# A change to a kernel

A Trainium2 kernel in Tile. Each change is traced through the code before it is run; then its result is given, and at the end why.

## The inputs

From the reference program:

~~~python
D_MODEL = 1024
BATCH = 1
SEQ = 512
DEPTH = 2
HEAD_DIM = 64
FOX_HEADS = 8
NSA_HEADS = 8
NSA_KV_HEADS = 2
NSA_GROUP = NSA_HEADS // NSA_KV_HEADS
CMP_BLOCK = 32
CMP_STRIDE = 16
CMP_HIDDEN = 4 * HEAD_DIM
SEL_BLOCK = 64
SEL_TOPK = 16
WINDOW = 512
Q_BLOCK = 128
ROPE_THETA = 500000.0
ROPE_DIM = HEAD_DIM // 4
D_FF = 4 * D_MODEL
RMS_EPS = 1e-6
FORGET_BIAS_INIT = 3.0
FORCE_SCORE = 1e6
NEG_BIG = -1e30
FOX_W = FOX_HEADS * HEAD_DIM
NSA_W = NSA_HEADS * HEAD_DIM
KV_W = NSA_KV_HEADS * HEAD_DIM
SPLITS = (FOX_W, FOX_W, FOX_W, FOX_HEADS, NSA_W, 6 * KV_W, 3 * NSA_HEADS, D_MODEL, D_MODEL)
D_IN = sum(SPLITS)
kernel_name = 'hybrid_fox_nsa_block'
_drawn_inputs = setup_inputs
def setup_inputs(seed: int = 0) -> dict:
    key = jax.random.key(seed)
    ks = jax.random.split(key, 17)
    f32 = jnp.float32
    nrm = lambda k, shape, fan_in: jax.random.normal(k, shape, f32) * fan_in ** -0.5
    return {
        'x': jax.random.normal(ks[0], (BATCH, SEQ, D_MODEL), f32),
        'norm_mix': 1.0 + 0.02 * jax.random.normal(ks[1], (DEPTH, D_MODEL), f32),
        'w_in': nrm(ks[2], (DEPTH, D_MODEL, D_IN), D_MODEL),
        'b_forget': FORGET_BIAS_INIT + 0.1 * jax.random.normal(ks[3], (DEPTH, FOX_HEADS), f32),
        'cmp_pos': 0.02 * jax.random.normal(ks[4], (DEPTH, 2, CMP_BLOCK, HEAD_DIM), f32),
        'cmp_w1': nrm(ks[5], (DEPTH, 2, CMP_BLOCK * HEAD_DIM, CMP_HIDDEN), CMP_BLOCK * HEAD_DIM),
        'cmp_b1': 0.02 * jax.random.normal(ks[6], (DEPTH, 2, CMP_HIDDEN), f32),
        'cmp_w2': nrm(ks[7], (DEPTH, 2, CMP_HIDDEN, HEAD_DIM), CMP_HIDDEN),
        'cmp_b2': 0.02 * jax.random.normal(ks[8], (DEPTH, 2, HEAD_DIM), f32),
        'w_o_fox': nrm(ks[9], (DEPTH, FOX_W, D_MODEL), FOX_W),
        'w_o_nsa': nrm(ks[10], (DEPTH, NSA_W, D_MODEL), NSA_W),
        'w_out': nrm(ks[11], (DEPTH, D_MODEL, D_MODEL), D_MODEL),
        'norm_mlp': 1.0 + 0.02 * jax.random.normal(ks[12], (DEPTH, D_MODEL), f32),
        'w_up': nrm(ks[13], (DEPTH, D_MODEL, D_FF), D_MODEL),
        'w_down': 0.5 * nrm(ks[14], (DEPTH, D_FF, D_MODEL), D_FF),
        'norm_final': 1.0 + 0.02 * jax.random.normal(ks[15], (D_MODEL,), f32),
    }
def setup_inputs(seed=0):
    import zlib
    import numpy as np
    out = dict(_drawn_inputs(seed))
    spreads = {}
    factors = {'norm_mix': 6.233,
     'b_forget': 3.511,
     'cmp_pos': 8.0,
     'cmp_b1': 8.0,
     'cmp_b2': 7.141,
     'norm_mlp': 3.565,
     'norm_final': 2.855}
    for name, (base, spread) in spreads.items():
        noise = np.random.default_rng([zlib.crc32(name.encode()), seed]).standard_normal(out[name].shape)
        drawn = base * np.exp(spread * noise) if base else spread * noise
        out[name] = __import__('jax').numpy.asarray(drawn.astype(out[name].dtype))
    for name, factor in factors.items():
        out[name] = (out[name] * factor).astype(out[name].dtype)
    return out
~~~

## The kernel

This version passes the check below. Parts that the changes do not touch are left out, as marked.

~~~python
from collections import deque
from contextlib import ExitStack
import numpy as np
import concourse.bacc as bacc
import concourse.bass as bass
import concourse.tile as tile
from concourse import mybir
from concourse.bass_utils import run_bass_kernel_spmd
F32 = mybir.dt.float32
F32R = mybir.dt.float32r
AF = mybir.ActivationFunctionType
OP = mybir.AluOpType
# ... lines 13 to 15 left out
T = 512
KT = D // 128
NB = T // 128
# ... lines 19 to 66 left out
def layout(a):
    d = {}
    d["xT"] = np.ascontiguousarray(a["x"].reshape(T, D).T.reshape(KT, 128, T))
    wb, wva, wg2, wo, wout, wup, wdn, wds, w1, small = ([] for _ in range(10))
# ... lines 71 to 111 left out
        small.append(np.concatenate([s[n] for n in COLS], axis=1))
# ... lines 113 to 121 left out
    cq, sq = rope_tables(np.arange(T))
    d["rope"] = np.ascontiguousarray(np.stack([cq, sq], axis=1))
    return d
def run(*gens):
    for g in gens:
        for _ in g:
            pass
class Body:
# ... lines 130 to 133 left out
        self.sb = P("sb", 1)
        self.ps = P("ps", 2, space=bass.MemoryType.PSUM)
        self.dp = P("dp", 1, space=bass.MemoryType.DRAM)
    BUFS = dict(raw=2, wh=2, wl=2, uh=8, ul=8, oh=8, ol=8, va=4, kd=2, q2=3, vn=1, e=2, t2=12, tmp=3,
                hl=1, r=1, crs=2, sx=3, small=1, cc=1, s4=6, big=1, kcz=1, g4=2)
    def t(self, tag, shape, dt=F32, name=None):
        return self.sb.tile(shape, dt, name=name or tag, tag=tag, bufs=self.BUFS[tag])
    def p(self, tag):
        return self.ps.tile([128, 512], F32, name="ps_" + tag, tag=tag, bufs=2)
# ... lines 143 to 149 left out
    def convert(self):
        nc = self.nc
        if not self.loaded:
            self.fetch()
        if not self.loaded:
            return
        raw, src, n = self.loaded.popleft()
        if self.spots:
            h, lo = self.spots.popleft()
        else:
            h = self.t("wh", [128, 1024], F32R)
            lo = self.t("wl", [128, 1024], F32R)
        nc.scalar.copy(h[:, :n], raw[:, :n])
        nc.vector.tensor_tensor(lo[:, :n], raw[:, :n], h[:, :n].bitcast(F32), op=OP.subtract)
        self.split.append((h, lo, src, n))
        self.fetch()
    def weights(self, src, n=1024):
        if not self.split:
            self.convert()
        h, lo, s, m = self.split.popleft()
# ... lines 170 to 174 left out
    spots = ()
    raws = deque()
    def gemm(self, ps, w, k0, xs, ks=8, start=True, stop=True):
        h, lo = w
# ... lines 179 to 190 left out
    def block(self, src, xs, done, tag="mm"):
        w = self.weights(src)
        ps = self.p(tag)
        yield from self.gemm(ps, w, 0, xs)
        done(ps)
    def make_u(self, x, g, k):
        nc = self.nc
        h = self.t("uh", [128, T], F32R)
        lo = self.t("ul", [128, T], F32R)
        nc.scalar.activation(h, x, AF.Copy, scale=g[:, k:k + 1])
        nc.vector.scalar_tensor_tensor(lo, x, g[:, k:k + 1], h.bitcast(F32), op0=OP.mult, op1=OP.subtract)
        return h, lo
    def sumsq(self, x, acc, last=False):
        nc = self.nc
        n = x.shape[-1]
        s = self.t("tmp", [128, T], name="sq")[:, :n]
        nc.scalar.activation(s, x, AF.Square)
        if not acc:
            self.sums = 0
            return [s]
        if last == "apart":
            return acc + [s]
        self.sums += 1
        if self.sums == 6:
            self.table(AF.Sqrt, s)
        o = acc[0]
        nc.vector.tensor_tensor(o, o, s, op=OP.add)
        return [o]
    def table(self, f, after):
        self.nc.scalar.activation(self.t("s4", [128, 1], name="warm"), after[:, :1], f)
    def rstd(self, acc, tags=("O", "O"), wait=iter(()), exp=True, copy=True):
        nc = self.nc
        n = acc[0].shape[-1] // 128
        ps = self.p(tags[0])
# ... lines 225 to 238 left out
        for _ in range(2):
            next(wait, None)
        ps = self.p(tags[1])[:, :128 * n]
# ... lines 242 to 246 left out
        R = self.t("r", [128, T], name="R")[:, :128 * n]
        nc.scalar.copy(R, ps)
        return R, rc
    def token_proj(self, srcs, n, banks, u):
        mm = self.nc.tensor.matmul
        for c in range(4):
            first = len(srcs[c]) == 2
            parts = []
            for j in range(2):
                if len(u) <= 2 * c + j:
                    self.first_u(u, 2 * c + j)
                if first:
                    h, lo = self.weights(srcs[c][j], n)
                    parts.append((h[:, :n], lo[:, :n]))
            if not first:
                h, lo = self.weights(srcs[c][0], 2 * n)
# ... lines 263 to 265 left out
            for j in range(2):
                uh, ul = u[2 * c + j]
                h, lo = parts[j]
                first, last = c == 0 and j == 0, c == 3 and j == 1
# ... lines 270 to 290 left out
    def hilo(self, x, scale):
        nc = self.nc
        hl = self.t("hl", [128, 2, T], F32R)
# ... lines 294 to 296 left out
    def k_pair(self, x, fox=None):
        hl = self.hilo(x, 1.0)
        kd = self.t("kd", [128, 2, 2, T], F32R)
        for e in range(2):
            for f in range(2):
                self.nc.sync.dma_start(kd[f * 64:(f + 1) * 64, e].bitcast(F32),
                                         hl[e * 64:(e + 1) * 64].bitcast(F32))
            if fox is not None:
# ... lines 305 to 307 left out
    def q_pair(self, x, fox=False):
        hl = self.hilo(x, 0.125)
        q2 = self.t("q2", [128, 2, T], F32R)
        for e in range(2):
            for f in range(2):
                self.nc.sync.dma_start(q2[f * 64:(f + 1) * 64, e].bitcast(F32),
                                         hl[e * 64:(e + 1) * 64, f].bitcast(F32))
# ... lines 315 to 317 left out
        for e in range(2):
# ... lines 319 to 321 left out
            self.nc.sync.dma_start(t[:64].bitcast(F32), hl[e * 64:(e + 1) * 64, 0].bitcast(F32))
            qx.append(t)
        return q2, qx
    def scores(self, u):
# ... lines 326 to 330 left out
        for i in range(NB):
            n = 128 * (i + 1)
            w = max(n, 256)
            ps = self.p("S")
# ... lines 335 to 341 left out
            nc.vector.tensor_tensor_reduce(e, ps[:, :n], self.mask[:, T - n:], -1.0, BIG, OP.add, OP.min, mx)
            nc.scalar.activation(e, e, AF.Exp, bias=mx, scale=-1.0, accum_out=sm[:, i:i + 1])
# ... lines 344 to 349 left out
        for i in range(NB):
            e = u["E"][i]
            if "gate" in u:
                nc.vector.tensor_scalar(e, e, r[:, i:i + 1], None, op0=OP.mult)
            else:
                nc.scalar.activation(e, e, AF.Copy, scale=r[:, i:i + 1])
    def transposes(self, u):
# ... lines 357 to 359 left out
        for g in range(3):
            ps = self.p("PT")
            if g < 2:
                todo = [(i, g) for i in range(g, NB)]
            else:
                todo = [(3, 3), (2, 2), (3, 2)]
            for j, (i, b) in enumerate(todo):
                nc.tensor.transpose(ps[:, j * 128:(j + 1) * 128], E[i][:, b * 128:(b + 1) * 128], self.ident)
            n = 128 * len(todo)
            h = self.t("t2", [128, T], F32R, name="pth")
            lo = self.t("t2", [128, T], F32R, name="ptl")
            nc.scalar.copy(h[:, :n], ps[:, :n])
            nc.vector.tensor_sub(lo[:, :n], ps[:, :n], h[:, :n].bitcast(F32))
            u["pt"].append((h, lo))
            yield
    def values(self, u):
        nc = self.nc
        if u.get("first", True):
            u["O"][0] = self.p("O")
        O = u["O"][0]
        first = u.get("first", True)
        pt = u["pt"]
        last = u.get("last", True)
        todo = [(0, 0, 0, 512), (1, 1, 0, 384), (2, 2, 128, 256), (3, 2, 0, 128)]
        for b, g, o, n in todo:
            v = u["v"](b)
            for f in range(2):
                nc.tensor.matmul(O[:, T - n:], v, pt[g][f][:, o:o + n],
                                 start=first and b == 0 and f == 0, stop=last and b == 3 and f == 1)
            yield
        if "after" in u:
            u["after"]()
    def out_half(self, O, o, e):
        nc = self.nc
        t = self.t("tmp", [128, T])
        s, f = slice(64 * e, 64 * e + 64), slice(64 * (1 - e), 64 * (1 - e) + 64)
        nc.scalar.copy(t[s], O[f])
        nc.vector.tensor_add(o[s], O[s], t[s])
    def out_pair(self, o):
        nc = self.nc
        h = self.t("oh", [128, T], F32R)
        lo = self.t("ol", [128, T], F32R)
        nc.scalar.copy(h, o)
        nc.vector.tensor_sub(lo, o, h.bitcast(F32))
        return h, lo
    def attend(self, units, fill, rate):
        n = len(units)
        owed = 0.0
        for t in range(n + 2):
            gens = []
            if t < n:
                while not units[t]["ready"]():
                    next(fill)
# ... lines 413 to 415 left out
            if t >= 2:
                gens.append(self.values(units[t - 2]))
            while gens:
                for g in list(gens):
                    try:
                        next(g)
                    except StopIteration:
                        gens.remove(g)
                owed += rate
                while owed >= 1.0:
                    owed -= 1.0
                    next(fill, None)
        run(fill)
    def compress(self, kc, vc, small, l):
        nc, a = self.nc, self.a
        A = []
        for x, pos in ((kc, "pos_k"), (vc, "pos_v")):
            t = [self.t("t2", [128, 8, 2, 32], name="ca") for _ in range(2)]
            v = x.rearrange("p (n j r) -> p r j n", j=8, r=2)
            for half in range(2):
                nc.vector.memset(t[half][:, :, 1, 31], 0.0)
                o = OFF[pos] + 8 * half
                nc.vector.tensor_copy(t[half][:, :, 0, 31], small[:, o:o + 8])
                for h in range(2):
                    for r in range(2):
                        copy = nc.scalar.copy if half else nc.vector.tensor_copy
                        copy(t[half][r * 64:(r + 1) * 64, :, h, :31], v[h * 64:(h + 1) * 64, r, :, half:half + 31])
                yield
            A.append(t)
        hp = self.p("O")
        loaded = deque()
# ... lines 447 to 453 left out
        for c in range(0, 8, 2):
# ... lines 455 to 458 left out
            w = [loaded.popleft() for _ in range(4)]
            for j in (3, 2, 1, 0):
                jj = 2 * c + j
                for i in (1, 0):
                    nc.tensor.matmul(hp[64 * i:64 * i + 64, :256], A[i][jj // 8][:, jj % 8],
# ... lines 464 to 468 left out
        nc.scalar.copy(h, hp[:, :256])
        pt = self.p("S")
# ... lines 471 to 479 left out
        nc.vector.tensor_scalar(x3, x3, 0.044715, 1.0, op0=OP.mult, op1=OP.add)
        nc.vector.tensor_mul(x3, x3, g)
        nc.scalar.activation(x3, x3, AF.Tanh, scale=float(np.sqrt(2.0 / np.pi)))
        G = self.t("tmp", [128, 4, 64], name="G")
        nc.vector.scalar_tensor_tensor(G, x3, 1.0, g, op0=OP.add, op1=OP.mult)
# ... lines 485 to 491 left out
        ps = self.p("S")
# ... lines 493 to 501 left out
        nc.scalar.activation(k, ps[:, :64], AF.Identity, bias=small[:, OFF["b2k"]:OFF["b2k"] + 1], scale=0.5)
# ... lines 503 to 508 left out
        nc.scalar.copy(self.kcz[:, :, 0, 96:128], k2)
# ... lines 510 to 512 left out
        for hk in range(2):
            nc.vector.scalar_tensor_tensor(v[:, hk], pv[:, hk * 64:hk * 64 + 64], 0.5, b2v, op0=OP.mult, op1=OP.add)
        for k in range(4):
            s = slice(32 * k, 32 * k + 32)
            z = self.vz[s, :, k % 2]
            nc.scalar.copy(z[:, :, :64], v[s])
            nc.vector.tensor_sub(z[:, :, 64:], v[s], z[:, :, :64].bitcast(F32))
    def cmp_probs(self, hk, q2):
        nc = self.nc
        sc = self.p("S")
# ... lines 523 to 528 left out
        nc.scalar.copy(s, sc)
        pt = self.p("PT")
        for b in range(NB):
            sl = slice(b * 128, (b + 1) * 128)
# ... lines 533 to 546 left out
        nc.vector.tensor_reduce(z, x3, AX.X, OP.add)
# ... lines 548 to 553 left out
        pt = self.p("PT")
        for b in range(NB):
            sl = slice(b * 128, (b + 1) * 128)
            nc.tensor.transpose(pt[:, sl], x[:, sl], self.ident)
        self.pc[hk] = []
        for f in range(2):
            c = self.t("t2", [128, T], F32R, name="cp")
            s, o = (slice(64 * e, 64 * e + 64) for e in (f, 1 - f))
            nc.scalar.copy(c[s], pt[s])
# ... lines 563 to 581 left out
    def forget(self, z):
        nc = self.nc
        f = [self.t("s32", [128, 32], name="f") for _ in range(5)]
        e, s, s2, p, m = f
        nc.vector.scalar_tensor_tensor(e, z, -1.0, z, op0=OP.mult, op1=OP.min)
        nc.scalar.activation(e, e, AF.Exp)
        nc.vector.tensor_scalar(s, e, 2.0, None, op0=OP.add)
# ... lines 589 to 591 left out
        nc.vector.tensor_scalar(p, s2, 1.0 / 15, None, op0=OP.mult)
        for c in (13, 11, 9, 7, 5, 3):
            nc.vector.scalar_tensor_tensor(p, p, 1.0 / c, s2, op0=OP.add, op1=OP.mult)
        nc.vector.scalar_tensor_tensor(p, p, 1.0, s, op0=OP.add, op1=OP.mult)
        nc.vector.tensor_scalar(m, z, 0.0, None, op0=OP.min)
        nc.vector.scalar_tensor_tensor(p, p, 2.0, m, op0=OP.mult, op1=OP.subtract)
        ps = self.p("S")
        for b in range(NB):
            lg = p[:, b * 8:(b + 1) * 8]
            s = slice(b * 128, (b + 1) * 128)
# ... lines 602 to 604 left out
        nc.scalar.copy(self.CC[0:8], ps[:8])
        nc.vector.tensor_sub(self.CC[32:40], ps[:8], self.CC[0:8].bitcast(F32))
    BUFS.update(th=1, s32=5, gates=1, z=1)
    def bank(self):
        return self.p(self.turn_tag())
    def turn_tag(self):
        self.turn += 1
        return ("mm", "S", "PT", "O")[self.turn % 4]
    turn = -1
    def order(self, l):
# ... lines 615 to 617 left out
        for c in range(4):
            s = a["wva"][l, c]
# ... lines 620 to 632 left out
                yield wb[14 + m // 2], 1024
        yield from ((wb[24 + m], 1024) for m in range(8))
        yield from ((wo[1][m], 1024) for m in range(4))
        yield from ((flat(a["wout"][l, m]), 1024) for m in range(8))
        yield from ((flat(a["wup"][l, j]), 1024) for j in range(self.PLAIN))
        yield from ((flat(a["wdn"][l, m]), 1024) for m in range(8))
        yield None
        if l + 1 < L:
            yield from ((a["wdt"][m], 1024, "e") for m in range(2))
        else:
            yield from ((flat(a["wde"][m]), 1024, *(("e",) if m < 2 else ())) for m in range(8))
# ... lines 644 to 656 stand in the diff
        run(g)
        small = self.small
        g2 = [self.p(t) for t in ("mm", "mm", "O", "O")]
        g = self.token_proj([[a["wg2"][l, c].rearrange("p j m -> p (j m)")] for c in range(4)], 288, g2, u)
        VF = []
        for b in range(NB):
            v = self.t("va", [128, 8, 128], F32R, name="vf")
            pv = va[b].rearrange("p (h d) -> p h d", h=8)
            nc.scalar.activation(v[:, :, :64], pv, AF.Copy, scale=rc[:, b:b + 1])
            nc.vector.scalar_tensor_tensor(v[:, :, 64:], pv, rc[:, b:b + 1], v[:, :, :64].bitcast(F32),
                                           op0=OP.mult, op1=OP.subtract)
            VF.append(v)
        run(g)
# ... lines 670 to 673 left out
        nc.vector.tensor_scalar(rch, rc, 0.5, None, op0=OP.mult)
        for b in range(NB):
            pv = g2[b][:, :256].rearrange("p (h d) -> p h d", h=4)
            r = rc[:, b:b + 1]
            nc.vector.scalar_tensor_tensor(z[:, b], g2[b][:, 256:264], r, small[:, OFF["bf"]:OFF["bf"] + 8],
                                           op0=OP.mult, op1=OP.add)
            nc.scalar.activation(th[:, b], g2[b][:, 264:288], AF.Tanh, scale=rch[:, b:b + 1])
            nc.scalar.activation(VN[:, b, :, :64], pv, AF.Copy, scale=r)
            nc.vector.scalar_tensor_tensor(VN[:, b, :, 64:], pv, r, VN[:, b, :, :64].bitcast(F32),
                                           op0=OP.mult, op1=OP.subtract)
        self.gates = gt = self.t("gates", [128, NB, 3, 8])
        nc.vector.tensor_scalar(gt, th.rearrange("p b (h c) -> p b c h", c=3), 0.5, 0.5, op0=OP.mult, op1=OP.add)
        for b in range(NB):
            nc.vector.tensor_scalar(gt[:, b, 0], gt[:, b, 0], self.const("rowv")[:, b:b + 1], None, op0=OP.mult)
        self.CRS = self.t("crs", [128, 2, T])
        nc.sync.dma_start(self.CRS, a["rope"])
        for i in range(2):
            nc.vector.tensor_tensor(self.CRS[:, i], self.CRS[:, i], R, op=OP.mult)
        self.forget(z.rearrange("p b h -> p (b h)"))
        st = {}
        def proj(i, key, fn, tag="mm"):
            def done(ps):
                st[key] = fn(ps)
            return self.block(wb[i], u, done, tag)
        def fox_unit(h):
            p, e = divmod(h, 2)
            un = dict(q=lambda: st["qa", p][0][:, e], qx=lambda: st["qa", p][1][e], k=lambda: st["ka", p][:, e], O=[None],
                      ready=lambda: ("qa", p) in st and ("ka", p) in st,
                      v=lambda b: VF[b][:, h])
            def after():
                if e == 0:
                    st["oa", p] = self.t("tmp2", [128, T], name="o")
                self.out_half(un["O"][0], st["oa", p], e)
                if e == 1:
                    st["oa", p] = self.out_pair(st["oa", p])
            un["after"] = after
# ... lines 710 to 715 left out
        def cmp_gen(hk):
            yield from self.cmp_probs(hk, [st.get(("qb", p)) for p in range(4)])
        def fill1():
# ... lines 719 to 722 left out
            rest = chain(fox_proj(2), fox_proj(3), proj(10, "ks", lambda ps: self.k_pair(self.roped(ps))),
                         qproj(0), qproj(1))
            yield from alternate(c, rest)
            yield from proj(11, "kw", lambda ps: self.k_pair(self.roped(ps)))
        self.pc = {}
        run(fox_proj(0, ("PT", "PT")))
        self.attend([fox_unit(h) for h in range(8)], fill1(), self.FOX_FILL)
        MA = [self.t("va", [128, 2, T], name="ma") for _ in range(4)]
        ya = [st["oa", p] for p in range(4)]
        def nsa_units(h):
# ... lines 733 to 735 left out
            def after():
                nc.tensor.matmul(O[0], self.vz[:, hk, r % 2], self.pc[hk][r // 2], start=False, stop=True)
                if e == 0:
                    st["ob", p] = self.t("tmp2", [128, T], name="o")
                self.out_half(O[0], st["ob", p], e)
                if e == 1:
                    st["ob", p] = self.out_pair(st["ob", p])
            q = lambda: st["qb", p][:, e]
            ready = lambda: ("qb", p) in st and "ks" in st
            a_ = dict(ready=ready, q=q, k=lambda: st["ks"][:, hk], O=O, v=lambda b: VN[:, b, hk], last=False,
                      gate=lambda: gt[:, :, 1, h])
            b_ = dict(ready=lambda: hk in self.pc and "kw" in st, q=q, k=lambda: st["kw"][:, hk], O=O, v=lambda b: VN[:, b, 2 + hk], first=False, last=False,
                      gate=lambda: gt[:, :, 2, h], after=after)
            return [a_, b_]
        def half(kind, m, w):
            xs = ya if kind == 0 else yb
            ps = self.p("mm")
            yield from self.gemm(ps, w, 4 * (m % 2), xs, ks=4)
            st["y"] = ps
        def gate_tanh(ps, tag="tmp"):
            s = self.t(tag, [128, T], name="gate")
            nc.vector.tensor_mul(s, ps, R)
            nc.scalar.activation(s, s, AF.Tanh, scale=0.5)
            return s
        def gated(m0):
# ... lines 761 to 763 left out
            for m in (m0, m0 + 1):
                yield from half(0, m, w)
                nc.vector.scalar_tensor_tensor(MA[m // 2][:, m % 2], st["ga", m], 1.0, st["y"],
                                               op0=OP.add, op1=OP.mult)
# ... lines 768 to 783 left out
        def mix():
            y = MA[len(mixed) // 2][:, len(mixed) % 2]
            h = self.t("oh", [128, T], F32R)
            lo = self.t("ol", [128, T], F32R)
            nc.scalar.activation(h, y, AF.Copy, scale=0.5)
            nc.vector.scalar_tensor_tensor(lo, y, 0.5, h.bitcast(F32), op0=OP.mult, op1=OP.subtract)
            mixed.append((h, lo))
        for m in range(8):
            if m % 2 == 0:
                w = self.weights(a["wo"][l, 1, m // 2].rearrange("p i c -> p (i c)"))
            run(half(1, m, w))
            t, y = st["gb", m], MA[m // 2][:, m % 2]
            nc.vector.scalar_tensor_tensor(t, t, 1.0, st["y"], op0=OP.add, op1=OP.mult)
# ... lines 797 to 801 left out
        x = [self.t("t2", [128, T], name="x") for _ in range(KT)]
        for k in range(KT):
            nc.scalar.dma_start(x[k], self.x_src[k])
        acc = []
        gm = self.gain[:, 16 * l + 8:16 * l + 16]
        u = []
        for m in range(8):
            ps = self.bank()
            w = self.weights(a["wout"][l, m].rearrange("p k c -> p (k c)"))
            run(self.gemm(ps, w, 0, mixed))
            nc.vector.tensor_add(x[m], x[m], ps)
            u.append(self.make_u(x[m], gm, m))
            acc = self.sumsq(x[m], acc, m == 7)
        return self.mlp(l, x, u, acc, gm)
    PLAIN = 8
    def mlp(self, l, x, u, acc, gm):
        nc, a = self.nc, self.a
        S = Pairs(self, l, x, gm)
        c4 = lambda: self.t("crs", [128, 2, T], name="c")
# ... lines 821 to 833 stand in the diff
        def act(ps, half):
            c = half[0][:, half[1]]
# ... lines 836 to 842 stand in the diff
            ps = self.bank()
            w = self.weights(a["wup"][l, j].rearrange("p k c -> p (k c)"))
            run(self.gemm(ps, w, 0, u))
            if j % 2 == 0:
                c = c4()
            pend.append((ps, (c, j % 2)))
            if j == 0:
                continue
            if R is None:
                R, _ = self.rstd(acc, (self.turn_tag(), self.turn_tag()))
                prep = S.prepare(R)
            for p in pend:
                act(*p)
            pend = []
            next(prep, None)
            next(prep, None)
        def downs():
            for m in range(8):
                ps = self.bank()
                w = self.weights(a["wdn"][l, m].rearrange("p k c -> p (k c)"))
# ... lines 863 to 868 stand in the diff
            chunks.append(S.chunk(3, 3))
        conv = S.convert(0)
        for i in range(40):
            next(D)
            if i % 5 in (0, 4):
                for _ in range(4):
                    next(prep, None)
            if i == 32:
                S.load(1)
            if i % 5 == 2 and i > 10:
                next(conv, None)
                if i > 20:
# ... lines 881 to 921 stand in the diff
                if m % 4 == 0:
# ... lines 923 to 937 stand in the diff
        n = T // 2
        spots = []
        for _ in range(2):
            t = self.t("kd", [128, 2, 1024], F32R, name="wkd")
            spots.append((t[:, 0], t[:, 1]))
        for tag in ("va", "va", "q2"):
            spots.append(tuple(self.t(tag, [128, 1024], F32R, name="w" + tag) for _ in range(2)))
        t = self.t("vn", [128, 2, 1024], F32R, name="wvn")
        spots.append((t[:, 0], t[:, 1]))
        spots = deque(spots)
        self.spots = spots
        ws = []
        xs = [[(h[:, s], lo[:, s]) for h, lo in acts] for s in (slice(0, n), slice(n, T))]
        def weigh():
            ws.append(self.weights(wdn[len(ws)].rearrange("p k c -> p (k c)")))
        def products(f, m):
            if f == 0 and m:
                weigh()
            ps = self.bank()[:, :n]
            if f == 0 and m == 0:
                weigh()
                yield from self.gemm(ps, ws[0], 0, xs[f][:7], ks=7, stop=False)
                p1 = self.bank()[:, :n]
                weigh()
                yield from self.gemm(p1, ws[1], 0, xs[f][:7], ks=7, stop=False)
                yield from self.gemm(ps, ws[0], 7, xs[f][7:], ks=1, start=False)
                add(f, 0, ps)
                yield from self.gemm(p1, ws[1], 7, xs[f][7:], ks=1, start=False)
                add(f, 1, p1)
            else:
                yield from self.gemm(ps, ws[m], 0, xs[f])
                add(f, m, ps)
        def add(f, m, ps):
            xm = x[m][:, f * n:(f + 1) * n]
            nc.vector.tensor_add(xm, xm, ps)
            acc[f] = self.sumsq(xm, acc[f], m == 7 and ("sum", "apart")[f])
            nc.scalar.activation(xm, xm, AF.Copy, scale=self.gain[:, 32 + m:33 + m])
        def out(f, wait):
            R, _ = self.rstd(acc[f], (self.turn_tag(), self.turn_tag()), wait=wait, exp=False, copy=f == 0)
            for k, w in ((0, 1), (1, 1), (2, 2), (4, 2), (6, 2)):
                y = self.t("t2", [128, 2, n], name="y")[:, :w]
                for j in range(w):
                    eng = nc.gpsimd if f == 0 and k + j in (0, 3, 5, 7) else nc.vector
                    eng.tensor_tensor(y[:, j], x[k + j][:, f * n:(f + 1) * n], R, op=OP.mult)
                nc.sync.dma_start(a["yT"][f, :, k:k + w], y)
        acc = [[], []]
        run(chain(*[products(0, m) for m in (0, 2, 3, 4, 5, 6, 7)]))
        rest = chain(*[products(1, m) for m in range(8)])
        for _ in range(6):
            next(rest)
        out(0, rest)
        run(rest)
# ... lines 990 to 998 left out
    def first_u(self, u, k):
# ... lines 1000 to 1002 left out
        self.acc = self.sumsq(x, self.acc, k == KT - 1)
    def go(self):
# ... lines 1005 to 1011 left out
        ps = self.p("PT")
        for _ in range(self.WARM):
# ... lines 1014 to 1016 left out
        self.xs = [self.dp.tile([128, T], F32, name=f"xs{k}") for k in range(KT)]
        self.x_src = [a["xT"][k] for k in range(KT)]
        self.acc, u = [], []
        self.plan = deque(x for l in range(L) for x in self.order(l))
        self.loaded, self.split = deque(), deque()
        self.raws = deque(("e", "e"))
        for l in range(L):
            u = self.layer(l, u)
            self.x_src = self.xs
class Pairs:
    def __init__(self, body, l, x, gm):
        self.b, self.nc, self.l, self.x, self.gm = body, body.nc, l, x, gm
# ... lines 1029 to 1035 stand in the diff
        up(4)
        for c, gs in ((0, (5, 6, 7, 8)), (1, (9, 10, 11, 12))):
            for g in gs:
                up(g)
            for i in range(4):
                self.src.append((wds[c, 2 * i + 1], wds[c, 2 * i], 4))
        for g in (13, 14, 15):
            up(g)
        if l + 1 < L:
            for i in range(4):
                self.src.append((body.a["wd3"][2 * i + 1], body.a["wd3"][2 * i], 3))
    def prepare(self, R):
        b, nc = self.b, self.nc
        t12h, t12l = (b.t("kd", [128, 2, 4, 256], F32R, name="t12") for _ in range(2))
        t34h = b.t("vn", [128, 2, 4, 256], F32R, name="t34")
        one = lambda tag: b.t(tag, [128, 4, 256], F32R, name="b_" + tag)
        t3l, t4l, h11, l11 = (one("va") for _ in range(4))
        h21, l21, h22 = (one("q2") for _ in range(3))
        l22 = one("hl")
        xs = [(h11, l11), (t12h[:, 0], t12l[:, 0]), (t12h[:, 1], t12l[:, 1]), (t34h[:, 1], t4l),
              (t34h[:, 0], t3l), (h21, l21), (h22, l22)]
        self.xs = [[(h[:, p], lo[:, p]) for p in range(4)] for h, lo in xs]
        V = nc.vector
        for p in range(4):
            q = []
            for i in (p, p + 4):
                t = b.t("t2", [128, T], name="bs")
                V.scalar_tensor_tensor(t, self.x[i], self.gm[:, i:i + 1], R, op0=OP.mult, op1=OP.mult)
                q.append(t)
                yield
            (b11, b12), (b21, b22) = ((t[:, :256], t[:, 256:]) for t in q)
            t12, t34 = (b.t("t2", [128, 2, 256], name="ts") for _ in range(2))
            V.tensor_tensor(t12[:, 0], b12, b11, op=OP.subtract)
            V.tensor_tensor(t12[:, 1], b22, t12[:, 0], op=OP.subtract)
            yield
            V.tensor_tensor(t34[:, 0], b12, b22, op=OP.subtract)
            V.tensor_tensor(t34[:, 1], b21, t12[:, 1], op=OP.subtract)
            yield
            A = nc.scalar
            A.copy(t12h[:, :, p], t12)
            A.copy(t34h[:, :, p], t34)
            A.copy(h11[:, p], b11)
            A.copy(h21[:, p], b21)
            A.activation(h22[:, p], b22, AF.Copy, scale=-1.0)
            f = lambda ap: ap.bitcast(F32)
            V.tensor_tensor(t12l[:, :, p], t12, f(t12h[:, :, p]), op=OP.subtract)
            yield
            V.tensor_tensor(t3l[:, p], t34[:, 0], f(t34h[:, 0, p]), op=OP.subtract)
            V.tensor_tensor(t4l[:, p], t34[:, 1], f(t34h[:, 1, p]), op=OP.subtract)
            yield
            V.tensor_tensor(l11[:, p], b11, f(h11[:, p]), op=OP.subtract)
            V.tensor_tensor(l21[:, p], b21, f(h21[:, p]), op=OP.subtract)
            yield
            V.scalar_tensor_tensor(l22[:, p], b22, -1.0, f(h22[:, p]), op0=OP.mult, op1=OP.subtract)
            yield
    def pin(self, first):
        b, last = self.b, {}
        for i in self.nc.cur_bb.bb.instructions[first:]:
            if i.engine in last:
                b.tc.add_manual_dep(i, last[i.engine].name, mybir.DependencyInfo(
                    mybir.DependencyClass.NoSync, mybir.DependencyReason.DATA), reason="order")
            last[i.engine] = i
    def chunk(self, c, n):
        return [[None] * n for _ in range(7)]
    def combos(self, c, xs, p):
        b, nc = self.b, self.nc
        V, A = nc.vector, nc.scalar
        f = lambda ap: ap.bitcast(F32)
        pair = lambda tag, dt=F32R: b.t(tag, [128, 2, 256], dt, name="k_" + tag)
        t13, t24 = (pair("tmp", F32) for _ in range(2))
        b11, b12, b21, b22 = (c[:, i, s] for i in range(2) for s in (slice(0, 256), slice(256, T)))
        q = b.t(("wh", "wl")[p % 2], [128, 4, 256], F32R, name="k_q")
        z = pair("t2")
        h13, h24 = pair("oh"), pair("oh")
        l13, l24 = pair("ol"), pair("ol")
        for i, hl in enumerate(((q[:, 0], q[:, 2]), (h13[:, 0], l13[:, 0]), (h24[:, 0], l24[:, 0]),
                                (h24[:, 1], l24[:, 1]), (h13[:, 1], l13[:, 1]), (q[:, 1], q[:, 3]),
# ... lines 1113 to 1140 stand in the diff
            *rows, p = self.src[k]
            self.raw[k] = []
            for r in rows:
                t = b.t(("e", "raw")[k % 2], [128, 1024], name="raw")[:, :256 * p]
                self.nc.sync.dma_start(t, r)
                self.raw[k].append(t)
    def blocks(self, k):
        r1, r2 = self.raw[k]
        n = 128 * self.src[k][2]
        return r1[:, :n], r1[:, n:], r2[:, :n], r2[:, n:]
    def sum(self, k, i):
        if k < len(self.src):
            a11, _, a21, a22 = self.blocks(k)
            s = self.sums.setdefault(k, {})
            o = s[i] = self.b.t("sx", [128, 512])[:, :128 * self.src[k][2]]
            x, y = (a21, a22) if i == 1 else (s[1], a11)
            self.nc.vector.tensor_tensor(o, x, y, op=OP.add)
    def source(self, k, i):
        a11, a12, _, a22 = self.blocks(k)
        s = self.sums.get(k, {})
        return (a11, s.get(1), s.get(2), a22, a11, a12, s.get(2))[i]
    def cast(self, k, i):
        ops = self.ops.setdefault(k, {})
        if k < len(self.src) and i not in ops:
            b = self.b
            n = 128 * self.src[k][2]
            h = b.t("uh", [128, 512], F32R, name="sh")[:, :n]
            lo = b.t("ul", [128, 512], F32R, name="sl")[:, :n]
            b.nc.scalar.copy(h, self.source(k, i))
            ops[i] = (h, lo)
    def rest(self, k, i):
        if k < len(self.src) and (k, i) not in self.rested:
            self.rested.add((k, i))
            nc = self.nc
# ... lines 1175 to 1187 stand in the diff
        for i in (0, 1, 2, 5, 4, 3, 6):
# ... lines 1189 to 1194 stand in the diff
        n = len(xs[i])
        def mm(w, x, **kw):
            self.nc.tensor.matmul(ps, w, x, skip_group_check=True, **kw)
        for p in range(n):
            c = slice(p * 128, (p + 1) * 128)
            xh, xl = xs[i][p]
# ... lines 1201 to 1297 stand in the diff
def beside(a, b):
    for _ in b:
        next(a, None)
        yield
    yield from a
def alternate(a, b):
    live = [a, b]
    while live:
        for g in list(live):
            try:
                next(g)
            except StopIteration:
# ... lines 1310 to 1326 left out
~~~

## The check

Each version is built for the chip and then run in the instruction-level simulator with its race detector on. The run must end, and the outputs must be finite and agree with the reference within bounds. A version can fail by a data race, a semaphore race, a deadlock, NaN or inf, wrong values, a read of memory that it has not written, or a refusal by the build. The simulator fills memory that was never written with NaN and refuses most reads of bytes that still belong to an earlier tile. Tile gives a tile its slot at its first write; tiles of one tag take their slots in the order in which the code first writes them, while other ready work may be reordered; a deadlock over slots is found when the kernel is built. The race detector takes semaphore waits and drains, with what follows from them, as order. Queue order serves between TensorE's matmuls and transposes, except in the row-tile case below; on another engine it does not order a compute instruction's write after an earlier compute instruction's read, whatever the distance. It also counts as data races, when nothing orders them, two engines on one PSUM bank and 32-partition quadrant, reads included; two matmuls from different row tiles of one tiling mode into one bank and quadrant; and two Pool instructions in which different Q7 cores both read or both write the same 16 partitions, the cores being counted from each operand's start partition. A wait on an engine's compute instruction covers its earlier compute instructions. Most reads of SBUF or PSUM bytes last written under another tensor's name are refused, padding included.

## Change 1, to the kernel above

~~~diff
--- before.py
+++ after.py
@@ -644,13 +644,15 @@
     def layer(self, l, u):
         nc, a = self.nc, self.a
         wb = a["wb"][l].rearrange("m p k c -> m p (k c)")
-        va = [self.p(t) for t in ("S", "S", "PT", "PT")]
+        va = [self.p(t) for t in ("PT", "S", "PT", "S")]
         src = [[a["wva"][l, c].rearrange("p j m -> p (j m)")] for c in range(4)]
         if l == 0:
             src[0] = [a["wva"][l, 0][:, j] for j in range(2)]
         g = self.token_proj(src, 512, va, u)
-        for _ in range(6 if l else 8):
+        for i in range(6 if l else 8):
             next(g)
+            if l and i == 2:
+                self.acc = self.late()
         self.R, self.rc = R, rc = self.rstd(self.acc, ("O", "O"), wait=g)
         if l:
             self.pinned()
@@ -821,13 +823,9 @@
         def plain(c, out):
             hl = [(self.t("oh", [128, T], F32R), self.t("ol", [128, T], F32R)) for _ in range(2)]
             out += hl
-            for _ in range(4):
-                yield
-            for i in range(2):
-                h, lo = hl[i]
-                nc.scalar.copy(h, c[:, i])
-                yield
-                nc.vector.tensor_tensor(lo, c[:, i], h.bitcast(F32), op=OP.subtract)
+            cast = lambda i: nc.scalar.copy(hl[i][0], c[:, i])
+            rest = lambda i: nc.vector.tensor_tensor(hl[i][1], c[:, i], hl[i][0].bitcast(F32), op=OP.subtract)
+            return dict(hq=lambda: cast(0), h13=lambda: cast(1), ql=lambda: rest(0), l13=lambda: rest(1))
         R = None
         pend = []
         acts = []
@@ -836,7 +834,8 @@
             nc.vector.scalar_tensor_tensor(c, ps, 0.0, R, op0=OP.max, op1=OP.mult)
             nc.scalar.activation(c, c, AF.Square)
             if half[1]:
-                run(plain(half[0], acts))
+                for f in plain(half[0], acts).values():
+                    f()
         halves = []
         S.load(0)
         for j in range(self.PLAIN):
@@ -863,6 +862,9 @@
                 yield from self.gemm(ps, w, 0, acts)
                 nc.vector.tensor_add(x[m], x[m], ps)
                 yield
+        def soon():
+            self.spots = deque([[self.t("va", [128, 1024], F32R, name="wva") for _ in range(2)]])
+            self.convert()
         D = downs()
         chunks = [S.chunk(c, 4) for c in (1, 2)]
         if l + 1 < L:
@@ -881,41 +883,34 @@
                     next(conv, None)
         run(prep)
         run(conv)
-        todo = S.todo
-        up = lambda g: S.up(g, c4)
         last = []
         mark = len(nc.cur_bb.bb.instructions)
-        c = up(4)
-        todo.append(S.combos(c, chunks[0], 0))
-        for p, g in enumerate((5, 6, 7)):
-            c = up(g)
-            todo.append(S.combos(c, chunks[0], p + 1))
-        c = up(8)
-        S.down(chunks[0])
-        todo.append(S.combos(c, chunks[1], 0))
-        for p, g in enumerate((9, 10, 11)):
-            c = up(g)
-            todo.append(S.combos(c, chunks[1], p + 1))
-        c = up(12)
-        S.down(chunks[1])
+        def up(job, *args):
+            c = S.up(c4)
+            S.jobs[S.done - 1] = job(c, *args)
+        def over(chunk, job, *args):
+            c = S.up(c4)
+            S.down(chunk)
+            S.jobs[S.done - 1] = job(c, *args)
+        for p in range(4):
+            up(S.combos, chunks[0], p)
+        over(chunks[0], S.combos, chunks[1], 0)
+        for p in range(1, 4):
+            up(S.combos, chunks[1], p)
         if l + 1 < L:
-            todo.append(S.combos(c, chunks[2], 0))
-            for p, g in enumerate((13, 14)):
-                c = up(g)
-                todo.append(S.combos(c, chunks[2], p + 1))
-            c = up(15)
-            todo.append(plain(c, last))
-            S.down(chunks[2])
+            over(chunks[1], S.combos, chunks[2], 0)
+            for p in (1, 2):
+                up(S.combos, chunks[2], p)
+            up(plain, last)
+            S.down(chunks[2], ({}, dict(h13=soon), dict(h13=soon)))
         else:
-            todo.append(plain(c, last))
-            for g in (13, 14, 15):
-                c = up(g)
-                todo.append(plain(c, last))
+            over(chunks[1], plain, last)
+            for _ in range(3):
+                up(plain, last)
         S.flush()
         self.pinned = lambda: S.pin(mark)
         u_next = []
         if l + 1 < L:
-            acc = []
             self.load_small(l + 1)
             for m in range(8):
                 ps = self.bank()
@@ -923,15 +918,18 @@
                     w = self.weights(a["wdt"][m // 4])
                 run(self.gemm(ps, w, 2 * (m % 4), last, ks=2))
                 nc.vector.tensor_add(x[m], x[m], ps)
-                nc.scalar.dma_start(self.xs[m], x[m])
                 for k in range(max(m - 1, 0), m) if m < 7 else (6, 7):
                     u_next.append(self.make_u(x[k], self.gain[:, 16 * l + 16:16 * l + 24], k))
-            for m in range(8):
-                acc = self.sumsq(x[m], acc, m == 7)
+            def late():
+                acc = []
+                for m in range(8):
+                    acc = self.sumsq(x[m], acc, m == 7)
+                    nc.sync.dma_start(self.xs[m], x[m])
+                return acc
+            self.late = late
         else:
             self.pinned()
             self.last(x, last, a["wde"])
-        self.acc = acc
         return u_next
     def last(self, x, acts, wdn):
         nc, a = self.nc, self.a
@@ -1029,7 +1027,7 @@
         self.raw, self.ops, self.src = {}, {}, []
         self.done = 0
         self.sums, self.rested = {}, set()
-        self.todo = deque()
+        self.jobs = {}
         wup, wds = body.a["wup"][l], body.a["wds"][l]
         flat = lambda m: wup[m].rearrange("p k c -> p (k c)")
         up = lambda g: self.src.append((flat(2 * g + 1), flat(2 * g), 4))
@@ -1113,28 +1111,30 @@
                                 (z[:, 0], z[:, 1]))):
             xs[i][p] = hl
         sub = lambda o, x, y: V.tensor_tensor(o, x, y, op=OP.subtract)
-        yield
-        sub(t13[:, 0], b12, b11)
-        sub(t13[:, 1], b12, b22)
-        yield
-        sub(t24[:, 0], b22, t13[:, 0])
-        sub(t24[:, 1], b21, t24[:, 0])
-        yield
-        yield
-        A.copy(q[:, :2], c[:, :, :256])
-        A.copy(h13, t13)
-        sub(q[:, 2:], c[:, :, :256], f(q[:, :2]))
-        yield
-        A.copy(h24, t24)
-        sub(l13, t13, f(h13))
-        sub(l24, t24, f(h24))
-        yield
-        A.activation(z[:, 0], b22, AF.Copy, scale=-1.0)
-        V.scalar_tensor_tensor(z[:, 1], b22, -1.0, f(z[:, 0]), op0=OP.mult, op1=OP.subtract)
+        def t13_():
+            sub(t13[:, 0], b12, b11)
+            sub(t13[:, 1], b12, b22)
+        def t24_():
+            sub(t24[:, 0], b22, t13[:, 0])
+            sub(t24[:, 1], b21, t24[:, 0])
+        return dict(t13=t13_, t24=t24_,
+                    hq=lambda: A.copy(q[:, :2], c[:, :, :256]),
+                    h13=lambda: A.copy(h13, t13), h24=lambda: A.copy(h24, t24),
+                    hz=lambda: A.activation(z[:, 0], b22, AF.Copy, scale=-1.0),
+                    ql=lambda: sub(q[:, 2:], c[:, :, :256], f(q[:, :2])),
+                    l13=lambda: sub(l13, t13, f(h13)), l24=lambda: sub(l24, t24, f(h24)),
+                    lz=lambda: V.scalar_tensor_tensor(z[:, 1], b22, -1.0, f(z[:, 0]), op0=OP.mult, op1=OP.subtract))
+    JOB = ("t13", "t24", "hq", "h13", "ql", "hz", "h24", "l13", "l24", "lz")
+    def side(self, k, name):
+        job = self.jobs.get(k, {}).pop(name, None)
+        if job:
+            job()
     def flush(self):
-        self.close()
-        while self.todo:
-            run(self.todo.popleft())
+        for name in ("relu21", "relu11", "relu2", "sq", "o3"):
+            self.after(name)
+        for k in sorted(self.jobs):
+            for name in self.JOB:
+                self.side(k, name)
     def load(self, k):
         if k < len(self.src):
             b = self.b
@@ -1175,13 +1175,16 @@
             h, lo = self.ops[k][i]
             src = self.source(k, i)
             nc.vector.tensor_tensor(lo, src, h.bitcast(F32), op=OP.subtract)
+    def add(self, k, i):
+        if k < len(self.src):
+            nc = self.nc
             a11, a12, a21, _ = self.blocks(k)
             if i == 0 and self.src[k][2] < 4:
                 nc.vector.tensor_tensor(a11, a11, a21, op=OP.add)
             elif i == 0:
                 nc.gpsimd.dma_start(a11, a21, accum_op=OP.add)
-            elif i == 2:
-                nc.gpsimd.dma_start(src, a12, accum_op=OP.add)
+            else:
+                nc.gpsimd.dma_start(self.sums[k][2], a12, accum_op=OP.add)
     def convert(self, k):
         self.sum(k, 1)
         self.sum(k, 2)
@@ -1189,6 +1192,8 @@
             self.cast(k, i)
             yield
             self.rest(k, i)
+            if i in (0, 2):
+                self.add(k, i)
             yield
     def product(self, ps, k, i, xs, new):
         h, lo = self.ops[k][i]
@@ -1201,97 +1206,106 @@
             mm(h[:, c], xh, start=new and p == 0, stop=False)
             mm(h[:, c], xl, start=False, stop=False)
             mm(lo[:, c], xh, start=False, stop=p == n - 1)
-    def unit(self, xs, out):
+    def after(self, name):
+        f = self.post.pop(name, None)
+        if f:
+            f()
+    def unit(self, xs, steps):
         b, nc = self.b, self.nc
         A = nc.scalar
         k = self.done
         self.done += 1
         n = k + 1
-        cast, rest = self.cast, self.rest
+        cast, rest, after = self.cast, self.rest, self.after
         bank = lambda: b.bank()[:, :256]
+        prev = lambda name: self.side(k - 1, name)
         def product(ps, i, new=False):
             self.product(ps, k, i, xs, new)
-        def side():
-            if self.todo and next(self.todo[0], StopIteration) is StopIteration:
-                self.todo.popleft()
         yz = b.t("tmp2", [128, 2, 256], name="yz")
         y, z = yz[:, 0], yz[:, 1]
-        a, q, d = bank(), bank(), bank()
+        a, q, d, r = bank(), bank(), bank(), bank()
+        now, post = steps(a, q, d, r, y, z)
         product(a, 0, True)
+        self.side(k - 2, "l24")
+        cast(k, 4)
+        self.sum(n, 1)
+        after("relu21")
+        cast(n, 0)
+        rest(k, 4)
+        after("relu11")
+        product(d, 1, True)
         A.activation(q, a, AF.Copy, scale=-1.0)
-        cast(n, 0)
-        self.close()
         rest(k, 3)
         self.load(k + 2)
         if k == len(self.src) - 2:
             b.plan.popleft()
             b.fetch()
-        self.sum(n, 1)
+        after("relu2")
+        rest(n, 0)
+        cast(k, 6)
+        product(q, 2)
         self.sum(n, 2)
-        side()
-        product(d, 1, True)
+        self.add(n, 0)
+        after("sq")
+        rest(k, 6)
         cast(n, 1)
-        rest(n, 0)
-        side()
-        product(q, 2)
+        product(a, 5)
+        prev("t13")
         A.activation(y, q, AF.Copy, scale=-1.0)
-        cast(k, 6)
         cast(n, 2)
+        prev("t24")
+        prev("hq")
+        self.side(k - 2, "lz")
+        product(q, 4)
+        now("o0")
+        rest(n, 2)
+        self.add(n, 2)
+        A.copy(z, d)
+        prev("h13")
+        prev("ql")
+        prev("hz")
+        product(d, 6)
+        prev("h24")
         rest(n, 1)
-        side()
-        product(a, 5)
-        A.copy(z, d)
+        A.copy(r, q)
+        prev("l13")
         cast(n, 5)
-        rest(k, 6)
-        rest(n, 2)
-        side()
-        product(q, 4)
-        r = bank()
-        A.copy(r, q)
+        cast(n, 3)
+        product(r, 3)
+        now("out2")
+        now("out1")
+        after("o3")
         rest(n, 5)
-        side()
-        out(0, a)
-        product(d, 6)
-        out(1, q, z)
-        cast(n, 4)
-        side()
-        product(r, 3)
-        out(2, d, y)
-        rest(n, 4)
-        cast(n, 3)
-        side()
-        self.left = lambda: out(3, r)
-    def close(self):
-        self.left()
-        self.left = lambda: None
-    def left(self):
-        pass
-    def up(self, g, c4):
+        self.post = post
+    post, jobs = {}, None
+    def up(self, c4):
         V, A = self.nc.vector, self.nc.scalar
         c = c4()
-        def out(i, ps, s=None):
-            if i == 0:
-                A.activation(c[:, 1, :256], ps, AF.Relu)
-            elif i == 1:
-                V.tensor_tensor(c[:, 0, 256:], s, ps, op=OP.add)
-            elif i == 2:
-                V.tensor_tensor(c[:, 1, 256:], s, ps, op=OP.subtract)
-            else:
-                A.activation(c[:, 0, :256], ps, AF.Relu)
-                A.activation(c[:, :, 256:], c[:, :, 256:], AF.Relu)
-                A.activation(c, c, AF.Square)
-        self.unit(self.xs, out)
+        def steps(a, q, d, r, y, z):
+            fs = dict(out2=lambda: V.tensor_tensor(c[:, 1, 256:], y, d, op=OP.subtract),
+                      out1=lambda: V.tensor_tensor(c[:, 0, 256:], z, q, op=OP.add))
+            post = dict(relu21=lambda: A.activation(c[:, 0, :256], r, AF.Relu),
+                        relu11=lambda: A.activation(c[:, 1, :256], a, AF.Relu),
+                        relu2=lambda: A.activation(c[:, :, 256:], c[:, :, 256:], AF.Relu),
+                        sq=lambda: A.activation(c, c, AF.Square))
+            return (lambda name: fs.get(name, int)()), post
+        self.unit(self.xs, steps)
         return c
-    def down(self, xs):
+    def down(self, xs, jobs=()):
         V = self.nc.vector
+        def add(x, ps, op=OP.add):
+            V.tensor_tensor(x, x, ps, op=op)
         for m in range(4):
             x2, x1 = self.x[2 * m], self.x[2 * m + 1]
-            def out(i, ps, s=None, x1=x1, x2=x2):
-                xa = (x1[:, :256], x2[:, 256:], x1[:, 256:], x2[:, :256])[i]
-                if s is not None:
-                    V.tensor_tensor(xa, xa, s, op=OP.add)
-                V.tensor_tensor(xa, xa, ps, op=OP.subtract if i == 2 else OP.add)
-            self.unit(xs, out)
+            def steps(a, q, d, r, y, z, x1=x1, x2=x2):
+                l, h = slice(0, 256), slice(256, T)
+                fs = dict(o0=lambda: add(x1[:, l], a),
+                          out2=lambda: (add(x1[:, h], y), add(x1[:, h], d, OP.subtract)),
+                          out1=lambda: (add(x2[:, h], z), add(x2[:, h], q)))
+                return (lambda name: fs.get(name, int)()), dict(o3=lambda: add(x2[:, l], r))
+            self.unit(xs, steps)
+            if m < len(jobs):
+                self.jobs[self.done - 1] = jobs[m]
 def chain(*gens):
     for g in gens:
         yield from g
~~~

### Trace

1. Hunks in order.
   - `layer`: `va` tags become PT, S, PT, S. For `l == 1`, `late()` runs after the third `next(g)`.
   - `plain`: returns a dict of lambdas (oh, ol tiles).
   - `act`: runs those lambdas at once.
   - `soon`: two "va" tiles become `spots`, then `convert()`.
   - Unit schedule: `todo` generators become `jobs`, keyed by unit number.
   - `late`: `sumsq` and the stores to `self.xs` move into layer 1; the stores go to `nc.sync`.
   - `combos`: dict of ten named jobs (tmp, wh/wl, t2, oh, ol).
   - `rest`/`add`: the accumulating adds are split off.
   - `unit`: four banks at the start, new order, deferred `post`.
   - `up`/`down`: supply `steps`.

2. `va`: four tiles still take two PT and two S slots and are used by index, so only the tags of b=0 and b=3 change. The last eight `bank()` tiles are each read by `nc.vector.tensor_add(x[m], x[m], ps)` before `token_proj` writes. `rstd` uses O, which is disjoint. Nothing arises.

3. Is `self.acc` set before use? For l=0 `first_u` fills it. For l=1 `u` has eight entries, so `first_u` is not needed, and `self.acc = self.late()` precedes `rstd`. `x` is the closure's list; `make_u` reads it without altering it. No t2 tile appears between, so the eight x slots simply live longer. Layer 1 reads `self.x_src = self.xs` much later through a DRAM pool tile, whose dependency Tile tracks.

4. Unit arithmetic. Old: a from product 0, q = -a, y = -q after product 2, z = d after product 1, r = q after product 4. New: `product(a, 0, True)`, `product(d, 1, True)`, then `A.activation(q, a, AF.Copy, scale=-1.0)` before `product(q, 2)` and before `product(a, 5)`. `y` is taken before `product(q, 4)`, `A.copy(z, d)` before `product(d, 6)`, and `A.copy(r, q)` after product 4 and before `product(r, 3)`. These are the same values. `out1` is z + q and `out2` is y - d. In `down`, x1 low gets a, x1 high y and -d, x2 high z and q, x2 low r, as before.

5. Do q and r still accumulate onto the ACT seed? The Trainium skill's PSUM page says VectorE and ScalarE writes leave `has_written` alone, so columns 0-255 need set bits. Before unit 0, `downs` runs eight full-width gemms over the four tags. Afterwards every unit keeps its first 256 columns set, because a `start` by a or d clears the bank and sets those columns again. The tag rotation is still four per unit. No bit is lost by the reorder.

6. Bank lifetime: relu11 reads a, and relu21 or o3 reads r, one unit later. The same tag is taken by unit k+1 in its second slot and by k+2 in the first. All three reads come inside k+1, so two slots are enough.

7. Sources. For n: `sum(n, 1)`, `cast(n, 0)`, `rest(n, 0)`, `sum(n, 2)`, and only then `self.add(n, 0)` changes a11. `cast(k, 4)` reads the changed a11 in the next unit. `cast(n, 2)` and `rest(n, 2)` precede `self.add(n, 2)`; `cast(k, 6)` follows in the next unit. Could an add run twice now that `rested` does not guard it? `convert` runs only for k=0 and units add only n = 1 upward, so each runs once. Each product's cast and rest precede it: 4, 6 and rest 3 in the same unit; 0, 1, 2, 5 in the previous one.

8. Slots. uh at unit start holds (k,0), (k,1), (k,2), (k,5), (k,3), five tiles. Casts and products then keep it at six at most, of 8. Unit 0 starts with seven from `convert`; `cast(1, 0)` is the eighth, and later ones follow finished products. ul peaks lower. sx: s(k,2), s(n,1), s(n,2) are three of 3, with s(k,1) already done. Raw: rest (k,4) and (k,3) precede `self.load(k + 2)`.

9. crs has 2. `lz` of unit k reads c in unit k+2, before that unit's `out2` first writes its own c. After `over`, c of unit 4 lasts to unit 10; `lz` there precedes c(10). tmp has 3: t13, t24 and the next t13; `l24` runs right after `product(a, 0, True)`, before that t13. z: 8 x tiles plus 4 is 12.

10. Is each combo complete before its product? Chunk 0, p=3 is `jobs[3]`: run in unit 4, with l24 and lz in unit 5, the first `down`. l24 is written before `product(q, 2)`, lz before `product(d, 6)`; l13 and ql are done in unit 4. `over` attaches to `S.done - 1` = 8, run in unit 9. Middle: chunk 1 p=3 (`jobs[11]`) finishes in unit 13, before the products that need it. Last: `jobs[18]` finishes l24 and lz in unit 20, and `plain` of unit 19 runs there after `sq`. oh then holds 6+2 tiles. For l=1, `flush` runs the last post, then hq, h13, ql, l13 in `JOB` order.

11. `soon` runs in units 22 and 23. The va tiles of `prepare` were last read by unit 19, the last up; four slots serve two pairs. The fetch for wdt comes earlier in unit 22, at `k == len(self.src) - 2`. `spots` empties after each `convert`, so later weights return to wh/wl, free after unit 23.

12. Does converting ahead deepen the weight queue until it deadlocks? `fetch` and the end of `weights` are left out. If `weights` converts one ahead, a third wh tile waits for the matmuls of the first. Those matmuls need only finished u, that weight and released banks, so no printed line makes a circle. A raw-tag fetch made early would wait only for rests in unit 23.

13. `pin` makes code order per engine. Waits found above point backward in code, so the pinned order does not cross itself. New operands are fp32 PSUM or SBUF on ScalarE/VectorE; no PSUM operand reaches Pool. The Trainium skill's DMA page requires a wait between an accumulate and other accesses of its bytes; a11 and s2 are Tile-tracked tiles, so the DMA waits for sum 2 and rest 2.

14. Weighing: no certain fault found. The riskiest new access is the deferred `lz` read of c, with two crs slots; it is closed because `self.side(k - 2, "lz")` stands before `now("out2")`. Remaining doubt lies in the unseen `fetch`/`weights` with `soon`. The forecast is a pass.

Verdict before the run: it passes the check (chance of passing: 77 in 100).

### Result

The version passed the check.

## Why change 1 passed

A near version deadlocked:

~~~text
DeadlockException: Deadlock detected!
Tile raw_6002 (needed by I-6003, InstDMACopy from kernel.py::1144) is waiting for a slot of tag 'e' of pool 'sb' (bufs=2); all of that tag's slots are held by raw_5695, raw_5697.
Tile k_q_5803 (needed by I-5901, InstTensorCopy from kernel.py::1120) is waiting for a slot of tag 'wh' of pool 'sb' (bufs=2); all of that tag's slots are held by k_q_5173, k_q_5487.
If the tiles on a line above must be live at the same time, raise bufs= for their tag or give some of them another tag.
  line 1336, in kernel: nc = build(arrays)
  line 1331, in build: with tile.TileContext(nc) as tc, ExitStack() as ctx:
~~~

From that version to this one:

~~~diff
--- before.py
+++ after.py
@@ -889,13 +889,15 @@
             c = S.up(c4)
             S.jobs[S.done - 1] = job(c, *args)
+        def over(chunk, job, *args):
+            c = S.up(c4)
+            S.down(chunk)
+            S.jobs[S.done - 1] = job(c, *args)
         for p in range(4):
             up(S.combos, chunks[0], p)
-        up(S.combos, chunks[1], 0)
-        S.down(chunks[0])
+        over(chunks[0], S.combos, chunks[1], 0)
         for p in range(1, 4):
             up(S.combos, chunks[1], p)
         if l + 1 < L:
-            up(S.combos, chunks[2], 0)
-            S.down(chunks[1])
+            over(chunks[1], S.combos, chunks[2], 0)
             for p in (1, 2):
                 up(S.combos, chunks[2], p)
@@ -903,6 +905,5 @@
             S.down(chunks[2], ({}, dict(h13=soon), dict(h13=soon)))
         else:
-            up(plain, last)
-            S.down(chunks[1])
+            over(chunks[1], plain, last)
             for _ in range(3):
                 up(plain, last)
~~~

The easiest break is the slot for the first combination of the next chunk. Each `combos` call takes `q = b.t(("wh", "wl")[p % 2], ...)`, so p=0 and p=2 of one chunk hold both "wh" slots until the last `down` unit of that chunk has read them.

With `over`, the unit 4 `up` is followed by four `down` units, 5 to 8, and only then is the job attached, to `S.done - 1` = 8. `hq` therefore first writes its `k_q` in unit 9, after every reader of the old tiles.

In the near version the job is attached to unit 4 and `prev("hq")` runs in unit 5. The message agrees: `k_q_5803`, needed by an `InstTensorCopy`, waits for tag 'wh' held by `k_q_5173` and `k_q_5487`. Only a `combos` call with an even p makes a `k_q` of that tag, so these two are p=0 and p=2 of the previous chunk. `pin` keeps ScalarE in code order, so casts that units 6 to 8 need stand behind that copy, and the old tiles are never released. The 'e' line is likely the same stall further on: `raw_6002` waits for tiles whose readers are stuck behind it.

The deciding rule comes from the check's text, the code and the message: a tile is given its slot at first write, and when all of its tag's slots are held, that write must not precede, in a pinned queue, work that all the holders still need.

On a chip. No chip run of this version is shown, and a pass in the simulator leaves that open.

The trace in hindsight. The forecast was right. Step 10 decided it, with "`over` attaches to `S.done - 1` = 8, run in unit 9", but it used this only to show operands complete before products. The slots of tag wh were never counted against that unit, nor the full chunk's eight oh tiles, although step 9 did count crs, tmp and t2. Step 13's claim that waits point backward therefore omitted the tag that fails in the near version. Steps 11 and 12 rest in part on the left-out `fetch` and the end of `weights`; the result settles that `soon` and the early fetch do not deadlock in this version.

To carry over. When deferred jobs are attached to a unit in a pinned schedule, count for every tag they first write (for `combos` here wh, wl, oh, ol, t2, tmp) whether a slot is free or the previous chunk's tiles have had their last reader before that write.
